# A change to a kernel

A Trainium2 kernel in raw Bass. Each change is traced through the code before it is run; then its result is given, and at the end why.

## The inputs

From the reference program:

~~~python
D_MODEL = 1024
BATCH = 1
SEQ = 512
DEPTH = 2
N_MEM = 256
EPS = 1e-6
SC_WIDTH = D_MODEL // 2
SC_GROUPS = 8
CONV_K = 3
POOL_WIDTH = D_MODEL // 2
POOL_WINDOWS = (2, 4, 8, 16)
POOL_GROUP = POOL_WIDTH // len(POOL_WINDOWS)
EVEN_IN = 3 * SC_WIDTH + POOL_WIDTH
EVEN_MIX = SC_WIDTH + POOL_WIDTH
ML_HEADS = 4
ML_HEAD_DIM = 128
ML_WIDTH = ML_HEADS * ML_HEAD_DIM
ML_CHUNK = 64
MLA_HEADS = 8
QK_NOPE = 64
QK_ROPE = 32
V_DIM = 64
Q_LORA = 384
KV_LORA = 256
MLA_WIDTH = MLA_HEADS * V_DIM
Q_BLOCK = 128
ROPE_THETA = 10000.0
ODD_SIZES = (ML_WIDTH, ML_WIDTH, ML_WIDTH, ML_WIDTH, 2 * ML_HEADS, Q_LORA, KV_LORA, QK_ROPE)
ODD_SPLIT = tuple(int(v) for v in np.cumsum(ODD_SIZES)[:-1])
ODD_IN = sum(ODD_SIZES)
ODD_MIX = ML_WIDTH + MLA_WIDTH
XA_HEADS = 4
XA_HEAD_DIM = 128
XA_WIDTH = XA_HEADS * XA_HEAD_DIM
FFN_HIDDEN = ((8 * D_MODEL + 3 * 256 - 1) // (3 * 256)) * 256
N_EVEN = (DEPTH + 1) // 2
N_ODD = DEPTH // 2
D_MIX = D_MODEL
N_DIRS = 2
DN_HEADS = 4
DN_DK = 128
def setup_inputs(seed=0):
    out = dict(first_inputs(seed))
    for name, value in second_inputs(seed + 1).items():
        if name != "x":
            out[name + "_2"] = value
    return out
def setup_inputs(seed=0):
    import zlib
    import numpy as np
    out = dict(_drawn_inputs(seed))
    spreads = {}
    factors = {'norm_xattn_g': 4.639,
     'mem_norm_g': 3.179,
     'od_q_norm_g': 8.0,
     'od_kv_norm_g': 6.548,
     'ffn1_norm_2': 3.444,
     'dn_norm_2': 19.439,
     'hy_f_freq_2': 8.0,
     'hy_norm_2': 13.217,
     'ffn2_norm_2': 5.882,
     'final_norm_2': 8.42}
    for name, (base, spread) in spreads.items():
        noise = np.random.default_rng([zlib.crc32(name.encode()), seed]).standard_normal(out[name].shape)
        drawn = base * np.exp(spread * noise) if base else spread * noise
        out[name] = __import__('jax').numpy.asarray(drawn.astype(out[name].dtype))
    for name, factor in factors.items():
        out[name] = (out[name] * factor).astype(out[name].dtype)
    return out
~~~

## The kernel

This version passes the check below. Parts that the changes do not touch are left out, as marked.

~~~python
from contextlib import ExitStack
import numpy as np
import concourse.bass as bass
from concourse import mybir
ALU = mybir.AluOpType
ACT = mybir.ActivationFunctionType
AX = mybir.AxisListType
F32 = mybir.dt.float32
F32R = mybir.dt.float32r
P = 128
S = 512
TC = S // P
D = 1024
KD = D // P
# ... lines 15 to 21 left out
NEG = -1e30
# ... lines 23 to 37 left out
        self.nb, self.kc, self.upb, self.bpu = nb, kc, upb, bpu
        self.layer, self.step = layer, step
# ... lines 40 to 45 left out
def linear(name, nblocks, kc, upb=1, bpu=1, out="fm", **kw):
# ... lines 47 to 96 left out
    for st in stages:
        st.plain = plain
        st.late = st.kind == "norm" and st.src == "X"
        st.own, st.early = st.n, 0
        if st.kind in ("norm", "rms"):
# ... lines 102 to 106 left out
        st.opens = st.kind == "linear" and prev is not None and prev.late
# ... lines 108 to 111 left out
        elif st.kind not in ("silu_qk", "rope", "net", "prep"):
            scaled = False
        prev = st
        st.next_unit = u
        st.u0, st.b0, st.h0, st.nrm, st.ffn, st.sq0 = u, b, h, norms, ffns, squares
        st.nth = seen.get(st.kind, 0)
# ... lines 118 to 137 left out
    for n, st in enumerate(hyenas):
        st.nrm_hy = n
    for st in stages:
        st.n_blocks = b
        st.last = st.kind == "linear" and st.u0 + st.nu == u
    return stages, u
def unit_fm(w, cols, ks):
    part = w[:, cols].reshape(-1, P, len(cols))[ks]
    part = part.transpose(1, 0, 2).reshape(P, -1)
    return np.pad(part, ((0, 0), (0, TILES * P - part.shape[1])))
def units_plain(w, kc=None):
    kc = w.shape[0] // P
# ... lines 150 to 163 left out
    for st in stages:
# ... lines 165 to 230 left out
    at, out = 0, {}
# ... lines 232 to 250 left out
    out, at = {}, 0
# ... lines 252 to 281 left out
    at, where = 0, {}
# ... lines 283 to 311 left out
def const_columns():
    ident = np.eye(P, dtype=np.float32)
# ... lines 314 to 317 left out
    mask = np.where(idx[None, :] > idx[:, None], NEG, 0.0)
# ... lines 319 to 327 left out
    parts = {"ident": ident, "invcnt": invcnt.reshape(P, -1), "mask": mask, "tri": tri, "rot": rot, "freq": freq[idx % half][:, None]}
    at, where = 0, {}
# ... lines 330 to 333 left out
def build(nc, wall, xT, memT, params, consts, pos, poolw, params2, consts2, feats, decays, mats, filters, out):
# ... lines 335 to 340 left out
    with ctx:
# ... lines 342 to 358 left out
        def sem(name):
            return ctx.enter_context(nc.semaphore(name))
        X = place("X", [P, KD, S])
# ... lines 362 to 372 left out
        CON = place("CON", [P, n_const])
# ... lines 374 to 388 left out
        EV_YA = put("EV_YA", [P, 4, S])
# ... lines 390 to 404 left out
        OZ = put("OZ", [P, 18, S])
        MV = put("MV", [P, TC, S])
        QM = put("QM", [96, 8, S])
        KM = put("KM", [96, 8, S])
        VM = put("VM", [P, TC, S])
        MPT = OZ[:, 12:17, :].rearrange("p a b -> p (a b)")
        QR = put("QR", [P, 2, S])
        MP = place("MP", [P, TC, S], at=put.at[0] - 4 * 2 * S)
        MS = place("MS", [P, 3, TC], at=put.at[0] + 4 * 2 * S)
# ... lines 414 to 429 left out
        DEST = {"XQ": XQ, "OZ": OZ, "MV": MV, "QM": QM, "KM": KM, "VM": VM, "QR": QR}
        ident = CON[:, ccol["ident"][0]:ccol["ident"][0] + P]
        mask = CON[:, ccol["mask"][0]:ccol["mask"][0] + P]
# ... lines 433 to 435 left out
        ident4 = ident.unsqueeze(1).to_broadcast([P, TC, P])
# ... lines 437 to 439 left out
        ACC = ctx.enter_context(nc.psum_tensor("ACC", [P, 4, S], F32))
        MIX = ctx.enter_context(nc.psum_tensor("MIX", [P, 4, S], F32))
# ... lines 442 to 450 left out
        t_ready = sem("t_ready")
        h_hi = sem("h_hi")
        h_ready = sem("h_ready")
# ... lines 454 to 481 left out
        out_done = sem("out_done")
        pos_landed = sem("pos_landed")
        angle_ready = sem("angle_ready")
        rope_tables = sem("rope_tables")
        rotated = sem("rotated")
        rope_done = sem("rope_done")
# ... lines 488 to 493 stand in the diff
        ma_copied = sem("ma_copied")
        ma_out = sem("ma_out")
        ml_turned = sem("ml_turned")
        ml_abs = sem("ml_abs")
        ml_log = sem("ml_log")
        ml_ls = sem("ml_ls")
# ... lines 500 to 598 left out
                self.eng, self.sem, self.n = eng, s, 0
            def __call__(self, ins):
                self.n = self.n + 1
                ins.then_inc(self.sem, 1)
                self.eng.wait_ge(self.sem, self.n)
        def in_period(st, i):
            per = 2 * st.bpu
# ... lines 606 to 611 stand in the diff
        pcol2, n_par2 = param2_columns()
        ccol2, cvals2 = const2_columns()
        PAR2 = place("PAR2", [P, n_par2], at=mem_at)
        CON2 = place("CON2", [P, cvals2.shape[1]], at=mem_at + (4 * n_par2 + 31) // 32 * 32)
        assert 4 * (n_par2 + cvals2.shape[1]) + 32 < 4 * KD * M_MEM
        negs = CON2[:, ccol2["negs"][0]:ccol2["negs"][0] + 2 * P].rearrange("p (d n) -> p d n", d=2)
# ... lines 618 to 671 left out
        for n, (at, w) in pcol2.items():
            pcol[n] = (at, w)
        COFF = [0, 512, 1024, 896]
        block = ctx.enter_context(nc.Block())
        @block.sync
        def _(sp):
            sp.dma_start(X[:], xT).then_inc(x_landed, 16)
# ... lines 679 to 718 left out
            sp.dma_start(out, X[:]).then_inc(out_done, 16)
# ... lines 720 to 768 left out
        def _(pe):
# ... lines 770 to 773 left out
            def pe_linear(st):
# ... lines 775 to 777 left out
                def period(i):
                    upp = 2 * st.upb
                    bpp = 2 * st.bpu
                    for j in in_period(st, i):
                        b = i * bpp + (st.b0 + j)
                        pair = (st.b0 + j) % 2
# ... lines 784 to 787 left out
                        for q in range(st.upb):
# ... lines 789 to 794 left out
                            if first_block and not tcs:
                                for k in ks:
                                    pe.wait_ge(h_ready, st.hin + k + 1)
                                    for m in range(2):
                                        c0 = (t0 + 2 * k + m) * P
                                        last = three(ACC[:, 2 * pair + m, :], WH[slot][:, c0:c0 + P], WL[slot][:, c0:c0 + P],
                                                     HH[:, k, :], HL[:, k, :], k == 0, k == st.kc - 1)
                            elif tcs:
                                for tc in range(tcs):
                                    if second_block and tc == 2:
                                        late_scale(st.norm)
                                    for k in ks:
                                        if tc == 0 and not st.whole:
                                            pe.wait_ge(h_ready, st.hin + k + 1)
                                        o = ACC[:, 2 * pair:2 * pair + 2, :].rearrange("p a (b n) -> p (a b) n", b=2)[:, tc]
# ... lines 810 to 813 left out
                            else:
                                for m in range(1 if st.half and isinstance(i, int) and i * bpp + j == st.nb - 1 else 2):
                                    if second_block and m == 1:
                                        late_scale(st.norm)
                                    for k in ks:
# ... lines 819 to 823 left out
                                        last = three(ACC[:, 2 * pair + m, 0:width],
# ... lines 825 to 873 left out
            def pe_xattn(st):
                o = st.nth * XH
                def scores(h):
                    if h == 0:
                        pe.wait_ge(block_done, st.b0)
                    if h >= 2:
                        pe.wait_ge(xs_exp, o + h - 1)
                    for tc in range(TC):
                        dst = ACC[:, 2 * (h % 2):2 * (h % 2) + 2, :].rearrange("p a (b n) -> p (a b) n", b=2)[:, tc]
                        mm = pe.matmul(dst, XQ[:, h, tc * P:tc * P + P], XK[:, h, :], start=True, stop=True)
                    mm.then_inc(xs_scores, 1)
                def turn(h):
                    pe.wait_ge(xs_probs, o + h + 1)
                    if h >= 1:
                        pe.wait_ge(xs_copied, o + h)
                    for mc in range(MC):
                        for tc in range(TC):
                            mm = pe.transpose(MIX[:, mc, tc * P:tc * P + P],
                                              XP[:, h % 2, tc, mc * P:mc * P + P], ident)
                    mm.then_inc(xs_turned, 1)
                def output(h):
                    pe.wait_ge(xs_copied, o + h + 1)
                    if h >= 2:
                        pe.wait_ge(t_ready, st.h0 + h - 1)
                    for mc in range(MC):
                        mm = pe.matmul(MIX[:, 2 + h % 2, :], XV[:, mc, h * P:h * P + P], XPT[:, h % 2, mc, :],
                                       start=(mc == 0), stop=(mc == MC - 1))
                    mm.then_inc(xs_out, 1)
# ... lines 902 to 908 left out
                output(XH - 1)
            def pe_prep(st):
                L = st.layer
                if st.step == 2:
# ... lines 913 to 919 left out
                    for tc in range(TC):
                        mm = pe.transpose(MIX[:, 3, 16 * tc:16 * tc + 16], DZ[0:16, 4, tc * P:tc * P + P], ident[0:16, 0:16])
# ... lines 922 to 936 left out
            def pe_delta(st):
# ... lines 938 to 941 left out
                def sums_of_g(h):
                    to = ACC[:, 0:2] if h % 2 == 0 else MIX[:, 2:4]
# ... lines 944 to 946 left out
                    for d in range(2):
                        for c in range(TC):
                            mm = pe.matmul(to[:, d, c * P:c * P + P], g8[:, c, 4 * d + h:4 * d + h + 1].to_broadcast([P, P]),
                                           tri if d == 0 else triT, start=True, stop=True)
                    mm.then_inc(dn_gb, 1)
                def products(h):
                    if h:
                        pe.wait_ge(dn_at, 4 * L + h)
                    for c in range(TC):
                        cs = slice(c * P, c * P + P)
                        mm = pe.matmul(ACC[:, 2 + c // 2, 256 * (c % 2):256 * (c % 2) + 256], DQ[:, 4 + h, cs],
                                       DQ[:, h:h + 5:4, cs], start=True, stop=True)
                    mm.then_inc(dn_kq, 1)
                def turn(h):
                    if h == 0:
                        pe.wait_ge(silu_done, 2 * L + 2)
                    else:
                        pe.wait_ge(dn_kv, 4 * L + h)
                    for c in range(TC):
                        pe.transpose(MIX[:, 0, c * P:c * P + P], DQ[:, 4 + h, c * P:c * P + P], ident)
                        mm = pe.transpose(MIX[:, 1, c * P:c * P + P], DQ[:, 8 + h, c * P:c * P + P], ident)
                    mm.then_inc(dn_tok, 1)
                def left(p, a, lev):
# ... lines 970 to 977 left out
                    for d in range(2):
                        for c in range(TC):
                            mm = pe.matmul(ACC[:, 2 * a + d, c * P:c * P + P], DT[:, h, d, c, :], XI[:, d, TC * h + c, :], start=True, stop=True)
                    mm.then_inc(dn_y, 1)
                def right(p, a, lev):
                    h = 2 * p + a
                    pe.wait_ge(dn_yc, 8 * L + 4 * p + 2 * lev + a + 1)
                    if lev == 0:
                        for d in range(2):
                            for c in range(TC):
                                mm = pe.matmul(ACC[:, 2 * a + d, c * P:c * P + P], XIT[:, d, TC * h + c, :], YS[:, a, d, c, :], start=True, stop=True)
                        mm.then_inc(dn_t, 1)
                def right_turned(p, a, lev):
# ... lines 991 to 993 left out
                    for d in range(2):
                        for c in range(TC):
                            mm = pe.matmul(ACC[:, 2 * a + d, c * P:c * P + P], YS[:, a, d, c, :], XIT[:, d, TC * h + c, :], start=True, stop=True)
                    mm.then_inc(dn_t, 1)
                def keys_solved(p, a):
# ... lines 999 to 1001 left out
                    for d in range(2):
                        for c in range(TC):
                            mm = pe.matmul(ACC[:, 2 * a + d, c * P:c * P + P], KG[:, a, d, c, :], XIT[:, d, TC * h + c, :], start=True, stop=True)
# ... lines 1005 to 1034 left out
                def output(p, s):
                    at = (s, TC - 1 - s)
                    if p and s == 0:
                        pe.wait_ge(dn_oc, 4 * L + 2)
                    if s:
                        for d in range(2):
                            for a in range(2):
                                h, b, cs = 2 * p + a, 2 * d + a, slice(at[d] * P, at[d] * P + P)
                                qe = E1[:, h, cs] if d == 0 else DQ[:, h, cs]
                                pe.matmul(MIX[:, 2 + a, cs], ST[:, (s - 1) % 2, b, :], qe, start=False, stop=False, skip_group_check=True)
                    pe.wait_ge(dn_ub, 8 * L + 4 * p + s + 1)
                    for d in range(2):
                        for a in range(2):
                            h, b, cs = 2 * p + a, 2 * d + a, slice(at[d] * P, at[d] * P + P)
                            mm = pe.matmul(MIX[:, 2 + a, cs], UB[:, b, :], AT[:, h, d, at[d], :], start=(s == 0 and d == 0),
                                           stop=(s == TC - 1), skip_group_check=True)
                    if s == TC - 1:
                        mm.then_inc(dn_o, 1)
                sums_of_g(0)
                sums_of_g(1)
                turn(0)
                products(0)
                sums_of_g(2)
                turn(1)
                products(1)
                sums_of_g(3)
                turn(2)
                products(2)
                turn(3)
# ... lines 1064 to 1082 left out
                output(0, 0)
# ... lines 1084 to 1087 left out
                output(0, 1)
# ... lines 1089 to 1093 left out
                output(0, 2)
# ... lines 1095 to 1098 left out
                output(0, 3)
# ... lines 1100 to 1103 left out
                for s in range(TC):
# ... lines 1105 to 1107 left out
                    output(1, s)
# ... lines 1109 to 1132 left out
            def pe_hyena(st):
# ... lines 1134 to 1136 left out
                def spectrum(n, a, b):
                    for fc, bank in ((0, ACC), (1, MIX)):
# ... lines 1139 to 1144 left out
                for o in range(2):
                    n = 2 * L + o
                    pe.wait_ge(hy_wo, 16 * (n + 1))
                    for q in range(4):
# ... lines 1149 to 1153 left out
                        for back in range(2):
                            first = 1 - back + p + 2 * P * kc
                            mm = pe.matmul(ACC[:, 2 * (q % 2) + back, :], HD[:, first:first + 2 * P - 1:2],
# ... lines 1157 to 1164 left out
                    for q in range(4):
                        p, kc = q // 2, q % 2
                        for m in range(4):
                            first = p + 2 * P * kc
                            mm = pe.transpose(ACC[:, q, m * P:m * P + P], HY[:, m, first:first + 2 * P - 1:2], ident)
# ... lines 1170 to 1181 left out
                            if fc:
                                mm.then_inc(hy_y, 1)
            def pe_mla(st):
                pe.wait_ge(block_done, st.b0)
                for m in range(2):
                    pe.matmul(MIX[:, m, :], rot, QR[:, m, :], start=True, stop=True).then_inc(rotated, 1)
# ... lines 1188 to 1213 stand in the diff
                    for kc in range(TC):
                        mm = pe.matmul(MIX[rows, 3, kc * P:S], VM[:, kc, 64 * h:64 * h + 64],
                                       MPT[:, 1280 * (h % 2) + COFF[kc]:1280 * (h % 2) + COFF[kc] + S - kc * P],
# ... lines 1217 to 1227 stand in the diff
                mm.then_inc(ml_turned, 1)
                pe.wait_ge(ml_ls, 1)
                for j in range(TC):
                    for i in range(j + 1):
                        mm = pe.matmul(MIX[:, 1, 4 * j:4 * j + 4], tri if i == j else ONES[:], LL[:, i, :],
                                       start=(i == 0), stop=(i == j))
                mm.then_inc(ml_f, 1)
                pe.wait_ge(ml_af, 1)
                for tc in range(TC):
                    pe.transpose(MIX[0:4, 2, tc * P:tc * P + P], LA[:, tc, :], ident)
                    mm = pe.transpose(MIX[0:4, 3, tc * P:tc * P + P], LF[:, tc, :], ident)
                mm.then_inc(ml_rows, 1)
                pe.wait_ge(ml_rowsm, 1)
                for tc in range(TC):
                    mm = pe.transpose(MIX[:, 0, 4 * tc:4 * tc + 4], LR[:, 3, tc * P:tc * P + P], ident[0:4, 0:4])
                mm.then_inc(ml_mcol, 1)
                pe.wait_ge(ml_em, 1)
                def head(h):
                    if h:
                        pe.wait_ge(ml_decay, h)
                    pe.matmul(MIX[:, 0, :], ident[0:4, h:h + 1].to_broadcast([4, P]), LR[:, 2, :], start=True, stop=True)
                    pe.matmul(MIX[:, 1, :], ident[0:4, h:h + 1].to_broadcast([4, P]), LR[:, 2, :], start=True, stop=False)
                    pe.matmul(MIX[:, 1, :], mask, ident4, start=False, stop=True).then_inc(ml_bcast, 1)
                    if h:
                        pe.wait_ge(ml_sw, h)
                    for kc in range(TC):
                        a, n = COFF[kc], S - kc * P
                        mm = pe.matmul(ACC[:, a // S, a % S:a % S + n], OZ[:, 4 + h, kc * P:kc * P + P],
                                       OZ[:, h, kc * P:S], start=True, stop=True)
                    mm.then_inc(ml_scores, 1)
                def sums(h):
                    pe.wait_ge(ml_sw, h + 1)
                    for tc in range(TC):
                        for kc in range(tc + 1):
                            a = COFF[kc] + (tc - kc) * P
# ... lines 1263 to 1266 left out
                    for kc in range(TC):
                        mm = pe.matmul(MIX[:, 3, kc * P:S], MV[:, kc, h * P:h * P + P],
                                       LW[:, h % 2, COFF[kc]:COFF[kc] + S - kc * P], start=(kc == 0), stop=(kc == TC - 1),
# ... lines 1270 to 1297 left out
        def _(act):
            step = Steps(act, act_step)
            def split_hi(n, add, i):
# ... lines 1301 to 1305 left out
                act.activation(WH[n % 2][:], RAW[n % 2][:], ACT.Copy).then_inc(w_hi, 1)
            def act_linear(st):
                def period(i):
                    for j in in_period(st, i):
                        b = i * (2 * st.bpu) + (st.b0 + j)
                        pair = (st.b0 + j) % 2
# ... lines 1312 to 1318 left out
                        if st.feeds and b < st.b0 + st.nb - 1:
                            c = 2 * (b - st.b0)
                            if st.feeds.early:
                                act.wait_ge(unit_done, st.u0)
                                hi_chunks(st.feeds.h0, range(c + 2), first=c)
# ... lines 1324 to 1329 left out
                        if st.out in ("conv5", "conv3"):
                            act.wait_ge(block_done, b + 1)
                            for m in range(2):
                                ch = i * 4 + (2 * (st.first + j) + m)
                                dst = DEST[st.dest][:, bass.ds(ch, 1), :].rearrange("p a n -> p (a n)")
                                if st.out == "conv5":
                                    a = act.activation(dst, CVT[:, j, m, :], ACT.Copy,
                                                       scale=PAR2[:, bass.ds(ch + (pcol[f"conv5{st.layer}"][0] + 24), 1)])
                                else:
                                    a = act.activation(dst, CVT[:, j, m, :], ACT.Identity,
                                                       scale=PAR2[:, bass.ds(ch + (pcol[f"conv3{st.layer}"][0] + 12), 1)],
                                                       bias=PAR2[:, bass.ds(ch + pcol[f"conv3b{st.layer}"][0], 1)])
                            a.then_inc(cv_center, 1)
                        if st.out == "even" and j == 0:
# ... lines 1344 to 1346 left out
                            act.activation(EV_GC[:], ACC[:, 2 * pair, :], ACT.Copy).then_inc(ev_gc, 1)
                periods(act, st, period)
            def hi_chunks(h0, dests, width=S, first=0):
                for c, d in list(enumerate(dests))[first:]:
                    act.wait_ge(t_ready, h0 + c + 1)
                    act.activation(HH[:, d, 0:width], T[:, (h0 + c) % 2, 0:width], ACT.Copy).then_inc(h_hi, 1)
            def square(st, c):
                if st.sq0 + c >= 2:
                    act.wait_ge(sq_used, st.sq0 + c - 1)
                src = {"X": X, "Z": OZ, "HY": HY}[st.src]
# ... lines 1357 to 1370 left out
            def act_root(st):
                act.wait_ge(sq_used, st.sq0 + st.n)
                act.activation(RN[:, 0, :], MIX[:, 0, 0:TC], ACT.Sqrt, bias=EPSC[:], scale=1.0 / (P * st.n)).then_inc(root_ready, 1)
            def act_norm(st):
                if not st.late:
                    act_squares(st)
                    act_root(st)
                    hi_chunks(st.h0, range(st.d0, st.d0 + st.n))
# ... lines 1379 to 1383 left out
                hi_chunks(st.h0, range(st.n), first=st.early)
# ... lines 1385 to 1391 left out
            def act_even(st):
                hi_chunks(st.h0, range(8))
            def act_xattn(st):
                o = st.nth * XH
                for h in range(XH):
# ... lines 1397 to 1399 left out
                    for tc in range(TC):
                        src = ACC[:, 2 * (h % 2):2 * (h % 2) + 2, :].rearrange("p a (b n) -> p (a b) n", b=2)[:, tc]
                        a = act.activation(XP[:, h % 2, tc, :], src, ACT.Exp, bias=XS[:, h % 2, 0, tc:tc + 1],
# ... lines 1403 to 1406 left out
                    if h >= 2:
                        hi_chunks(st.h0 + h - 2, [h - 2])
                copy_turned(st, XH - 1)
                hi_chunks(st.h0 + XH - 2, [XH - 2, XH - 1])
            def copy_turned(st, h):
# ... lines 1412 to 1415 left out
                act.activation(XPT[:, h % 2, :, :], MIX[:, 0:2, :], ACT.Copy).then_inc(xs_copied, 1)
            def act_mem(st):
                if st.nth == 0:
                    act_mem_norm(st)
                hi_chunks(st.h0, range(KD), M_MEM)
            def act_mem_norm(st):
# ... lines 1422 to 1428 left out
                act.activation(RN[:, 0, 0:MC], MIX[:, 0, 0:MC], ACT.Sqrt, bias=EPSC[:], scale=1.0 / D).then_inc(mem_root, 1)
# ... lines 1430 to 1434 left out
            def act_prep(st):
# ... lines 1436 to 1444 left out
                if st.step == 3:
# ... lines 1446 to 1449 left out
                    act.activation(GL[:, 2], GL[:, 1], ACT.Exp, scale=-1.0)
                    act.activation(GL[:, 4, 0, :], PAR2[:, pcol[f"alog{L}"][0]:pcol[f"alog{L}"][0] + 8], ACT.Exp).then_inc(dn_ge, 1)
                    act.wait_ge(dn_ge, 4 * L + 2)
                    act.activation(GL[:, 6], GL[:, 0], ACT.Ln)
                    act.activation(GL[:, 5], GL[:, 2], ACT.Ln, bias=ONES[:, 0:1]).then_inc(dn_ge, 1)
# ... lines 1455 to 1458 left out
                if st.step == 5:
                    act.wait_ge(dn_gc, 2 * L + 2)
                    for k in range(3):
                        a = act.activation(GT[:, 3 + k], GT[:, k], ACT.Exp)
                    a.then_inc(dn_ge, 1)
            def act_delta(st):
# ... lines 1465 to 1467 left out
                def decays(h):
                    o = 4 * L + h
                    sums = ACC[:, 0:2] if h % 2 == 0 else MIX[:, 2:4]
                    act.wait_ge(dn_dg, o + 1)
                    act.activation(DT[:, h], DT[:, h], ACT.Exp).then_inc(dn_dt, 1)
                    if h >= 2:
                        act.wait_ge(dn_qe, o - 1)
                    act.activation(E1[:, h, :], sums[:, 0, :], ACT.Exp)
                    act.activation(T[:, h % 2, :], sums[:, 1, :], ACT.Exp).then_inc(dn_e1, 1)
                def copy_tokens(h):
# ... lines 1478 to 1480 left out
                    act.activation(DQ[:, 4 + h:9 + h:4, :], MIX[:, 0:2, :], ACT.Copy).then_inc(dn_kv, 1)
                def grown_keys(p, a):
# ... lines 1483 to 1487 left out
                    for d in range(2):
                        for c in range(TC):
                            k = act.activation(KG[:, a, d, c, :], DQ[:, 4 + h, c * P:c * P + P], ACT.Copy, scale=EG[:, d, c, h:h + 1])
                    k.then_inc(dn_kgd, 1)
                def copy_left(p, a, lev):
                    act.wait_ge(dn_y, 8 * L + 4 * p + 2 * lev + a + 1)
                    act.activation(YS[:, a].rearrange("p d c n -> p d (c n)"), ACC[:, 2 * a:2 * a + 2, :], ACT.Copy).then_inc(dn_yc, 1)
                def copy_keys(p, a):
                    act.wait_ge(dn_uw, 4 * L + 2 * p + a + 1)
                    act.activation(WT[:, 2 * p + a].rearrange("p d c n -> p d (c n)"), ACC[:, 2 * a:2 * a + 2, :], ACT.Copy,
                                   scale=-1.0).then_inc(dn_wt, 1)
                def copy_values(p, s):
# ... lines 1500 to 1502 left out
                    act.activation(SQ[:, 0, :], MIX[:, 0, :], ACT.Copy).then_inc(dn_ub, 1)
                def copy_out(p):
                    act.wait_ge(dn_o, 2 * L + p + 1)
                    for a in range(2):
                        act.activation(DQ[:, 8 + 2 * p + a, :], MIX[:, 2 + a, :], ACT.Copy).then_inc(dn_oc, 1)
# ... lines 1508 to 1543 left out
                hi_chunks(st.h0, range(4))
# ... lines 1545 to 1548 left out
            def act_hyena(st):
                L = st.layer
                split_hi(st.next_unit, 0, 0)
                for o in range(2):
                    n = 2 * L + o
                    for k in range(2):
                        for fc, bank in ((0, ACC), (1, MIX)):
# ... lines 1556 to 1558 left out
                            act.activation(T[:], bank[:, 1:4:2, :], ACT.Copy).then_inc(hy_odd, 1)
                        if k == 0:
                            act.wait_ge(hy_zt, n + 1)
                            act.activation(ZT, ACC[:], ACT.Copy).then_inc(hy_ztc, 1)
            def act_rope(st):
                act.wait_ge(angle_ready, 1)
                act.activation(SIN[:], ANG[:, 2, :], ACT.Sin)
                act.activation(COS[:], ANG[:, 3, :], ACT.Sin).then_inc(rope_tables, 1)
            def act_mla(st):
# ... lines 1568 to 1593 stand in the diff
                act.wait_ge(act_step, 1)
                act.activation(LT[:, 2, :], LT[:, 1, :], ACT.Ln, bias=ONES[:, 0:1]).then_inc(ml_log, 1)
                act.activation(OZ[:, 8:12, :], OZ[:, 8:12, :], ACT.Sigmoid).then_inc(ml_sig, 1)
                act.wait_ge(ml_mcol, 1)
                act.activation(LN[:, 0, :], MIX[:, 0, 0:16], ACT.Exp).then_inc(ml_em, 1)
                for h in range(4):
                    act.wait_ge(ml_bcast, h + 1)
                    if h:
                        act.wait_ge(ml_sw, h)
                    for kc in range(TC):
                        a, n = COFF[kc], S - kc * P
                        d = act.activation(LE[:, a:a + P], MIX[:, 1, kc * P:kc * P + P], ACT.Exp, bias=LA[:, kc, h:h + 1])
                        if n > P:
                            act.activation(LE[:, a + P:a + n], MIX[:, 0, (kc + 1) * P:S], ACT.Exp, bias=LA[:, kc, h:h + 1])
# ... lines 1608 to 1613 left out
                hi_chunks(st.h0, range(4))
# ... lines 1615 to 1626 left out
        def _(v):
# ... lines 1628 to 1631 left out
            def dve_linear(st):
# ... lines 1633 to 1638 left out
                def period(i):
                    if not (st.opens and isinstance(i, int) and i == 0):
                        step.n = i * per + n0
                    for j in in_period(st, i):
                        b = i * (2 * st.bpu) + (st.b0 + j)
                        pair = (st.b0 + j) % 2
# ... lines 1645 to 1655 left out
                        two = ACC[:, 2 * pair:2 * pair + 2, :]
                        off = i * (2 * st.bpu) + j
                        if st.out in ("conv5", "conv3"):
# ... lines 1659 to 1661 left out
                            v.tensor_tensor(CVT[:, j], two, scale2, ALU.mult).then_inc(block_done, 1)
                            v.wait_ge(cv_center, cv)
                            for k in taps:
                                for m in range(2):
                                    ch = i * 4 + (2 * (st.first + j) + m)
                                    sh = k - mid
                                    to = slice(max(0, -sh), S - max(0, sh))
                                    fr = slice(max(0, sh), S - max(0, -sh))
                                    w = PAR2[:, bass.ds(ch + (pcol[f"{st.out}{st.layer}"][0] + 12 * k), 1)]
                                    dst = DEST[st.dest][:, bass.ds(ch, 1), to].rearrange("p a n -> p (a n)")
# ... lines 1672 to 1677 left out
                        elif st.out == "fm" and st.half and isinstance(off, int) and off == st.nb - 1:
                            v.tensor_tensor(DEST[st.dest][:, 2 * off, :], two[:, 0, :], scale, ALU.mult).then_inc(block_done, 1)
                        elif st.out == "fm" and st.scaled:
                            v.tensor_tensor(DEST[st.dest][:, bass.ds(off * 2, 2), :], two, scale2, ALU.mult).then_inc(block_done, 1)
                        elif st.out == "fm":
                            v.tensor_copy(DEST[st.dest][:, bass.ds(off * 2, 2), :], two).then_inc(block_done, 1)
                        elif st.out == "fm_mem":
                            v.tensor_copy(XK[:, bass.ds(off * 2, 2), :], two[:, :, 0:M_MEM]).then_inc(block_done, 1)
                        elif st.out == "tm_mem":
                            v.tensor_copy(XV[:, :, bass.ds(off * 256, 256)],
                                          ACC[:, 2 * pair, :].rearrange("p (b n) -> p b n", b=2)).then_inc(block_done, 1)
                        elif st.out == "tm" and st.scaled:
                            v.tensor_tensor(DEST[st.dest][:, :, bass.ds(off * 256, 256)],
                                            two.rearrange("p a (b n) -> p (a b) n", b=2),
                                            RN[:, 4, :].unsqueeze(2).to_broadcast([P, TC, 256]), ALU.mult).then_inc(block_done, 1)
                        elif st.out == "tm":
                            v.tensor_copy(DEST[st.dest][:, :, bass.ds(off * 256, 256)],
                                          two.rearrange("p a (b n) -> p (a b) n", b=2)).then_inc(block_done, 1)
                        elif st.out == "nope":
                            dst = DEST[st.dest][0:64, 4 * off:4 * off + 4, :].rearrange("p (m e) n -> p m e n", e=2)
                            v.tensor_copy(dst[:, :, 0, :], two[0:64])
                            v.tensor_copy(dst[:, :, 1, :], two[64:128]).then_inc(block_done, 1)
                        elif st.out == "resid":
                            x2 = X[:, bass.ds(off * 2, 2), :]
                            v.scalar_tensor_tensor(x2, two, st.scale, x2, ALU.mult, ALU.add).then_inc(block_done, 1)
# ... lines 1703 to 1706 left out
                        elif st.out == "ffn":
                            f = i * 2 + (st.ffn * KF + j)
                            v.tensor_tensor(SG[:], two[:, 0, :], scale, ALU.mult).then_inc(gate_ready, 1)
                            if not (isinstance(i, int) and f < 2):
                                v.wait_ge(hid_ready, f - 1)
                            v.tensor_tensor(T[:, j, :], two[:, 1, :], scale, ALU.mult).then_inc(block_done, 1)
# ... lines 1713 to 1719 left out
                        elif st.out == "even" and j == 0:
                            v.wait_ge(ev_gc, i + 1)
                            v.tensor_tensor(EV_U[:], two[:, 1, :], scale, ALU.mult).then_inc(block_done, 1)
# ... lines 1723 to 1729 left out
                        elif st.out == "even":
                            ya, one = EV_YA[:, bass.ds(i, 1), :], scale.unsqueeze(1)
                            step(v.tensor_tensor(ya, two[:, 0:1, :], one, ALU.mult))
                            step(v.tensor_tensor(ya, ya, EV_CV[:].unsqueeze(1), ALU.mult))
                            v.tensor_tensor(EV_XB[:, bass.ds(i, 1), :], two[:, 1:2, :], one, ALU.mult).then_inc(block_done, 1)
# ... lines 1735 to 1764 left out
            def late_chunks(st, first, end):
                for c in range(first, end + 1):
                    if c < end:
                        if st.h0 + c >= 2:
                            v.wait_ge(h_ready, st.h0 + c - 1)
                        v.tensor_scalar(T[:, (st.h0 + c) % 2, :], X[:, c, :], par(st.gain, c), None, ALU.mult).then_inc(t_ready, 1)
# ... lines 1771 to 1773 left out
            def dve_norm(st):
# ... lines 1775 to 1786 left out
                src = {"X": X, "Z": OZ, "HY": HY}[st.src]
# ... lines 1788 to 1791 left out
            def dve_rms(st):
# ... lines 1793 to 1795 left out
                for c in range(KD):
                    step(v.scalar_tensor_tensor(X[:, c, :], X[:, c, :], par(st.gain, c), MIX[:, 1, :], ALU.mult, ALU.mult))
# ... lines 1798 to 1833 left out
            def dve_xattn(st):
                o = st.nth * XH
                def maximum(h):
                    v.wait_ge(xs_scores, o + h + 1)
                    src = ACC[:, 2 * (h % 2):2 * (h % 2) + 2, :].rearrange("p a (b n) -> p (a b) n", b=2)
                    step(v.tensor_reduce(XS[:, h % 2, 2, :], src, AX.X, ALU.max))
# ... lines 1840 to 1878 left out
            def dve_mla(st):
# ... lines 1880 to 1883 left out
                v.tensor_tensor(SQ[0:32, 0, :], T[0:32, 0, :], T[0:32, 1, :], ALU.add).then_inc(rope_done, 1)
                v.wait_ge(rope_done, 1)
                for m in range(2):
                    step(v.tensor_tensor(T[:, 0, :], QR[:, m, :], COS[:], ALU.mult))
                    step(v.tensor_tensor(T[:, 1, :], MIX[:, m, :], SIN[:], ALU.mult))
                    for j in range(4):
                        r = slice(32 * j, 32 * j + 32)
                        a = v.tensor_tensor(QM[64:96, 4 * m + j, :], T[r, 0, :], T[r, 1, :], ALU.add)
# ... lines 1892 to 1900 stand in the diff
                    step(v.reciprocal(MS[:, 2, :], MS[:, 1, :]))
                    for tc in range(TC):
                        a = v.tensor_scalar(MP[:, tc, 0:P * (tc + 1)], MP[:, tc, 0:P * (tc + 1)], MS[:, 2, tc:tc + 1], None, ALU.mult)
                    a.then_inc(ma_probs, 1)
                    v.wait_ge(ma_probs, h + 1)
                def pair(c):
# ... lines 1907 to 1922 stand in the diff
                v.wait_ge(ml_turned, 1)
                step(v.tensor_tensor(LG[:], MIX[:, 0, 0:32].rearrange("p (a b) -> p a b", a=TC),
                                     bias.unsqueeze(1).to_broadcast([P, TC, 8]), ALU.add))
                f, i = LG[:, :, 4:8], LG[:, :, 0:4]
                v4 = lambda ap: ap.rearrange("p (a b) -> p a b", a=TC)
                v.scalar_tensor_tensor(v4(LT[:, 0, :]), f, -1.0, f, ALU.mult, ALU.max).then_inc(ml_abs, 1)
# ... lines 1929 to 1942 left out
                for h in range(4):
# ... lines 1944 to 1947 left out
                    v.scalar_tensor_tensor(LW[:, h % 2, :], ACC[:].rearrange("p a b -> p (a b)")[:, 0:1280], float(P) ** -0.5,
# ... lines 1949 to 2020 left out
            def dve_delta(st):
# ... lines 2022 to 2027 left out
                kq = ACC[:, 2:4, :].rearrange("p a (b s n) -> p (a b) s n", b=2, s=2)
                def differences(h):
                    sums = ACC[:, 0:2, :] if h % 2 == 0 else MIX[:, 2:4, :]
# ... lines 2031 to 2061 left out
                def corner(tile, a, h, d, rows, cols):
                    return v.tensor_scalar(tile[rows, d, TC * h:TC * h + TC, cols],
                                           ACC[rows, 2 * a + d, :].rearrange("p (c n) -> p c n", c=TC)[:, :, cols], -1.0, None, ALU.mult)
# ... lines 2065 to 2171 left out
            def dve_hyena(st):
                L = st.layer
                def combine(n, fc, dst):
                    bank = (ACC, MIX)[fc]
# ... lines 2176 to 2192 left out
                for o in range(2):
                    n = 2 * L + o
                    for q in range(4):
# ... lines 2196 to 2198 left out
                        step(v.tensor_tensor(a, ACC[:, 2 * (q % 2), :], DEC[:, q % 2, 0, :], ALU.mult))
                        step(v.tensor_tensor(b, ACC[:, 2 * (q % 2) + 1, :], DEC[:, q % 2, 1, :], ALU.mult))
# ... lines 2201 to 2265 left out
~~~

## The check

Each version is built for the chip and then run in the instruction-level simulator with its race detector on. The run must end, and the outputs must be finite and agree with the reference within bounds. A version can fail by a data race, a semaphore race, a deadlock, NaN or inf, wrong values, a read of memory that it has not written, or a refusal by the build. The simulator fills memory that was never written with NaN and refuses most reads of bytes that still belong to an earlier tile. The race detector takes semaphore waits and drains, with what follows from them, as order. Queue order serves between TensorE's matmuls and transposes, except in the row-tile case below; on another engine it does not order a compute instruction's write after an earlier compute instruction's read, whatever the distance. It also counts as data races, when nothing orders them, two engines on one PSUM bank and 32-partition quadrant, reads included; two matmuls from different row tiles of one tiling mode into one bank and quadrant; and two Pool instructions in which different Q7 cores both read or both write the same 16 partitions, the cores being counted from each operand's start partition. A wait on an engine's compute instruction covers its earlier compute instructions. Most reads of SBUF or PSUM bytes last written under another tensor's name are refused, padding included.

## Change 1, to the kernel above

~~~diff
--- before.py
+++ after.py
@@ -488,6 +488,7 @@
         kr_spread = sem("kr_spread")
         ma_scores = sem("ma_scores")
         ma_max = sem("ma_max")
+        ma_freed = sem("ma_freed")
         ma_exp = sem("ma_exp")
         ma_probs = sem("ma_probs")
         ma_turned = sem("ma_turned")
@@ -606,6 +607,11 @@
             return range(min(per, st.nb - i * per) if isinstance(i, int) else per)
         def unit_of(st, i, j):
             return st.u0 + j, i * (2 * st.upb)
+        def causal_scores(h):
+            one, two = 2 * (h % 2), 2 * (h % 2) + 1
+            return [ACC[:, two, 384:512], MIX[:, 2, 0:256], ACC[:, two, 0:384], ACC[:, one, :]]
+        def causal_turned(kc):
+            return [MIX[:, 0, :], MIX[:, 1, 0:384], MIX[:, 0, 0:256], MIX[:, 1, 384:512]][kc]
         def done_after(st, i, j):
             n, add = unit_of(st, i, (j // st.bpu + 1) * st.upb)
             return n + add
@@ -1188,26 +1194,34 @@
                 pe.matmul(MIX[0:32, 2, :], rot[0:32, 0:32], OZ[0:32, 17, :], start=True, stop=True).then_inc(rotated, 1)
                 def scores(h):
                     if h == 0:
+                        pe.wait_ge(rope_done, 2)
+                        pe.wait_ge(kr_spread, 1)
+                    if h == 4:
                         pe.wait_ge(rope_done, 3)
-                        pe.wait_ge(kr_spread, 1)
-                    else:
-                        pe.wait_ge(ma_exp, h)
-                    for tc in range(TC):
+                    if h >= 2:
+                        pe.wait_ge(ma_exp, h - 1)
+                    for tc in (3, 2, 0, 1):
                         n = P * (tc + 1)
-                        pe.matmul(ACC[:, tc, 0:n], QM[:, h, tc * P:tc * P + P], KM[:, h, 0:n], start=True, stop=False)
-                        mm = pe.matmul(ACC[:, tc, n - P:n], ident, mask, start=False, stop=True)
-                    mm.then_inc(ma_scores, 1)
+                        if tc == 1 and h:
+                            pe.wait_ge(ma_freed, h)
+                        to = causal_scores(h)[tc]
+                        pe.matmul(to, QM[:, h, tc * P:tc * P + P], KM[:, h, 0:n], start=True, stop=False)
+                        mm = pe.matmul(to[:, n - P:n], ident, mask, start=False, stop=True)
+                        if tc < 2:
+                            mm.then_inc(ma_scores, 1)
                 def turn(h):
                     pe.wait_ge(ma_probs, h + 1)
                     if h:
-                        pe.wait_ge(ma_copied, h)
-                    for kc in range(TC):
-                        for tc in range(kc, TC):
-                            at = COFF[kc] + (tc - kc) * P
-                            mm = pe.transpose(MIX[:, at // S, at % S:at % S + P], MP[:, tc, kc * P:kc * P + P], ident)
-                    mm.then_inc(ma_turned, 1)
+                        pe.wait_ge(ma_copied, 3 * h)
+                    for kcs in ((0,), (1, 3), (2,)):
+                        if kcs == (2,):
+                            pe.wait_ge(ma_copied, 3 * h + 1)
+                        for kc in kcs:
+                            for tc in range(kc, TC):
+                                mm = pe.transpose(causal_turned(kc)[:, (tc - kc) * P:(tc - kc) * P + P], MP[:, tc, kc * P:kc * P + P], ident)
+                        mm.then_inc(ma_turned, 1)
                 def output(h):
-                    pe.wait_ge(ma_copied, h + 1)
+                    pe.wait_ge(ma_copied, 3 * h + 3)
                     if h >= 2 and h % 2 == 0:
                         pe.wait_ge(t_ready, st.h0 + h // 2)
                     rows = slice(64 * (h % 2), 64 * (h % 2) + 64)
@@ -1217,11 +1231,14 @@
                                        start=(kc == 0), stop=(kc == TC - 1), skip_group_check=True)
                     mm.then_inc(ma_out, 1)
                 scores(0)
-                for h in range(8):
+                scores(1)
+                turn(0)
+                for h in range(1, 8):
                     if h < 7:
                         scores(h + 1)
                     turn(h)
-                    output(h)
+                    output(h - 1)
+                output(7)
             def pe_mlstm(st):
                 for tc in range(TC):
                     mm = pe.transpose(MIX[:, 0, 8 * tc:8 * tc + 8], OZ[32:40, 17, tc * P:tc * P + P], ident[32:40, 32:40])
@@ -1568,26 +1585,33 @@
                 act.wait_ge(rope_done, 1)
                 act.activation(KM[64:96, :, :], SQ[0:32, 0, :].unsqueeze(1).to_broadcast([32, 8, S]), ACT.Copy).then_inc(kr_spread, 1)
                 for h in range(8):
-                    act.wait_ge(ma_max, h + 1)
                     if h:
-                        act.wait_ge(ma_turned, h)
-                        copy_causal(st, h - 1)
+                        copy_causal(h - 1, 0)
+                        copy_causal(h - 1, 1)
+                        act.wait_ge(ma_turned, 3 * h)
                     else:
                         act.wait_ge(rope_done, 3)
-                    for tc in range(TC):
-                        a = act.activation(MP[:, tc, 0:P * (tc + 1)], ACC[:, tc, 0:P * (tc + 1)], ACT.Exp, bias=MS[:, 0, tc:tc + 1],
+                    act.wait_ge(ma_max, h + 1)
+                    for tc in (1, 3, 2, 0):
+                        a = act.activation(MP[:, tc, 0:P * (tc + 1)], causal_scores(h)[tc], ACT.Exp, bias=MS[:, 0, tc:tc + 1],
                                            scale=96.0 ** -0.5, accum_out=MS[:, 1, tc:tc + 1])
+                        if tc == 1:
+                            a.then_inc(ma_freed, 1)
                     a.then_inc(ma_exp, 1)
-                    if h >= 2 and h % 2 == 0:
+                    if h:
+                        copy_causal(h - 1, 2)
+                    if h >= 3 and h % 2:
                         hi_chunks(st.h0 + h // 2 - 1, [4 + h // 2 - 1])
-                act.wait_ge(ma_turned, 8)
-                copy_causal(st, 7)
+                for part in range(3):
+                    copy_causal(7, part)
                 hi_chunks(st.h0 + 3, [7])
-            def copy_causal(st, h):
-                if h >= 2:
+            def copy_causal(h, part):
+                act.wait_ge(ma_turned, 3 * h + part + 1)
+                if h >= 2 and part == 0:
                     act.wait_ge(ma_out, h - 1)
-                act.activation(MPT[:, 1280 * (h % 2):1280 * (h % 2) + 1280],
-                               MIX[:, 0:3, :].rearrange("p a b -> p (a b)")[:, 0:1280], ACT.Copy).then_inc(ma_copied, 1)
+                at = 1280 * (h % 2) + (0, 512, 1024)[part]
+                act.activation(MPT[:, at:at + (512, 512, 256)[part]], MIX[:, (0, 1, 0)[part], 0:(512, 512, 256)[part]], ACT.Copy)\
+                    .then_inc(ma_copied, 1)
             def act_mlstm(st):
                 act.wait_ge(ml_abs, 1)
                 act.activation(LT[:, 1, :], LT[:, 0, :], ACT.Exp, scale=-1.0).then_inc(act_step, 1)
@@ -1892,9 +1916,11 @@
                     a.then_inc(rope_done, 1)
                     v.wait_ge(rope_done, m + 2)
                 def maximum(h):
-                    v.wait_ge(ma_scores, h + 1)
-                    for tc in range(TC):
-                        step(v.tensor_reduce(MS[:, 2, tc:tc + 1], ACC[:, tc, 0:P * (tc + 1)], AX.X, ALU.max))
+                    v.wait_ge(ma_scores, 2 * h + 1)
+                    for tc in (3, 2, 0, 1):
+                        if tc == 1:
+                            v.wait_ge(ma_scores, 2 * h + 2)
+                        step(v.tensor_reduce(MS[:, 2, tc:tc + 1], causal_scores(h)[tc], AX.X, ALU.max))
                     v.tensor_scalar(MS[:, 0, :], MS[:, 2, :], -96.0 ** -0.5, None, ALU.mult).then_inc(ma_max, 1)
                 def probs(h):
                     v.wait_ge(ma_exp, h + 1)
@@ -1907,16 +1933,21 @@
                     v.wait_ge(ma_out, 2 * c + 2)
                     v.wait_ge(h_ready, st.h0 + c - 1)
                     v.tensor_copy(T[:, (st.h0 + c) % 2, :], MIX[:, 3, :]).then_inc(t_ready, 1)
+                def pair_lo(c):
                     v.wait_ge(h_hi, st.h0 + c + 1)
                     v.tensor_tensor(HL[:, 4 + c, :], T[:, (st.h0 + c) % 2, :], HH[:, 4 + c, :], ALU.subtract).then_inc(h_ready, 1)
                 maximum(0)
                 for h in range(8):
                     probs(h)
+                    if h >= 5 and h % 2:
+                        pair_lo((h - 5) // 2)
+                    if h >= 3 and h % 2:
+                        pair((h - 3) // 2)
                     if h < 7:
                         maximum(h + 1)
-                    if h >= 2 and h % 2 == 0:
-                        pair(h // 2 - 1)
                 pair(3)
+                pair_lo(2)
+                pair_lo(3)
             def dve_mlstm(st):
                 bias = PAR[:, pcol["gbias"][0]:pcol["gbias"][0] + 8]
                 LGf = LG[:].rearrange("p a b -> p (a b)")
~~~

### Trace

1. Hunks in order.
   - A new semaphore `ma_freed`.
   - `causal_scores(h)` gives tc3 ACC bank 2(h%2), tc2 and tc0 columns 0:384 and 384:512 of the next ACC bank, and tc1 MIX bank 2 columns 0:256. `causal_turned(kc)` uses MIX banks 0 and 1.
   - PE: scores run in order 3,2,0,1 with two `ma_scores` increments a head. Turns come in three parts with three `ma_turned` increments. The two old waits on `ma_copied` become multiples of three, one for 3h+1 is added before kc2, and outputs run one head late.
   - ACT: exp order is 1,3,2,0, `ma_freed` follows tc1, and the copy is in three parts.
   - DVE: the maxima follow the new places. `pair` is split into `pair` and `pair_lo`, and both are moved.

2. Shapes. Widths are 128(tc+1): tc0 `384:512` is 128, tc1 is 256, tc2 is 384, tc3 is 512. The mask slice `to[:, n - P:n]` gives 0:128, 128:256, 256:384 and 384:512, all inside. Turned blocks are (4-kc)·128 wide: 512, 384, 256, 128. The copies put bank 0 at MPT 0, bank 1 at 512 and bank 0's 256 columns at 1024. COFF is [0, 512, 1024, 896]; bank 1 columns 384:512 land at 896, which is kc3. The layout agrees with `output`.

3. Does tc0's `start=True` damage tc2 in the same bank? The PSUM page of the Trainium skill says the flag clears bits over the whole bank, not data. Both tc2 matmuls, the mask add included, are issued before tc0's first, and matmuls complete in order. No later accumulation onto tc2 needs its bits. kc1 and kc3 share bank 1 only as transposes, which do not accumulate. Values stand.

4. Start of the heads. `scores(0)` now waits `rope_done` 2 instead of 3. Increment 1 follows the key rope and 2 follows m=0, which fills QM heads 0 to 3; `scores(4)` waits 3. Heads 1, 2 and 3 need only m=0. KM rows 64:96 come under `kr_spread` 1. DVE may still read MIX bank 1 for m=1 while PE writes ACC and MIX 2, which are other banks. The `MIX[0:32, 2, :]` product belongs to the key rope before increment 1 (its own line is left out). MP starts at `put.at[0] - 4 * 2 * S`, on QR, so exp(0) must not pass the QR reads: `act.wait_ge(rope_done, 3)` remains.

5. Reuse of score banks. scores(2) waits `ma_exp` 1, so exp(0), and max(0) before it, are finished with ACC 0 and 1. scores(7) waits `ma_exp` 6, exp(5), same parity. MIX 2 is single: `pe.wait_ge(ma_freed, h)` means tc1's exp of head h-1 has been read, and ACT had waited `ma_max`, so DVE is finished as well. DVE reads MIX 2 only after `ma_scores` 2h+2; its first three reads need 2h+1, given after tc3, tc2 and tc0. While ACT goes on with tc3,2,0 of head h, PE and DVE work in the other ACC pair and MIX 2. No bank is shared there.

6. Turn banks. turn(0): `ma_turned` 1 after kc0, 2 after kc1 and kc3, then wait `ma_copied` 1, kc2 into bank 0, count 3. ACT part 0 waits 1, part 1 waits 2, part 2 waits 3. Part 1 reads bank 1 while kc2 writes bank 0. turn(1) waits `ma_copied` 3; turn(7) waits 21. These match the copies of the previous head.

7. Can exp(h) overwrite MP too early? ACT waits `ma_turned` 3h before it: all transposes of h-1 are complete. Those transposes waited `ma_probs`, so the DVE scaling is over too. MS row 1 is rewritten only after `ma_max` h+1, which follows probs(h-1); MS row 0 is rewritten after `ma_exp`. Row 2 is guarded by the retained `v.wait_ge(ma_probs, h + 1)` and by `step`, still four per maximum.

8. MPT has two halves. copy(h,0) for h≥2 waits `ma_out` h-1, the output of head h-2; parts 1 and 2 follow on ACT. output(h) waits `ma_copied` 3h+3. For h=7 that is 24, and 8·3 increments exist.

9. Cycle check, middle trip. In PE trip 3, scores(4) needs `ma_exp` 3 and `ma_freed` 4. exp(3) needs max(3) and `ma_turned` 9; turn(2)'s kc2 needs copy(2,0), which needs `ma_out` 1, issued in PE trip 1. After exp(3), ACT does copy(2,2), then `hi_chunks` waits t_ready h0+1. DVE gives it in `pair(0)` after probs(3), needing `ma_out` 2: output(1) waits `ma_copied` 6 and follows turn(2), which copy(2,0) has released. ACT goes on to copy(3,0), needing `ma_out` 2. output(2) then finds t_ready h0+1.

10. Trips 5 and 7. exp(5) depends on scores(5) and turn(4), issued before output(4), which waits `pair(1)`. `pair(1)` needs output(3), placed after turn(4). `pair_lo(0)` before it needs h_hi h0+1 from ACT trip 3. Trip 7: copy(6,0) needs `ma_out` 5, PE trip 5; `pair_lo(1)` needs h_hi h0+2 from trip 5; `pair(2)` needs `ma_out` 6, output(5) of trip 6. turn(7)'s kc2 waits 22, copy(7,0), after ACT's chunk 2, whose t_ready is `pair(2)`. output(6) waits t_ready h0+3, then output(7), `pair(3)`, chunk 3. Nothing circles.

11. Does the split of `pair` let T be overwritten? `pair(2)` rewrites chunk 0's slot and waits h_ready h0+1, reached by `pair_lo(0)` in trip 5. `pair(3)` waits h0+2, reached by `pair_lo(1)`. `pair_lo` waits h_hi, which ACT gives after t_ready, so its read of T is ordered after the write. HH destinations are 4,5,6 at h=3,5,7, then 7.

12. MIX 3: `pair(c)` reads after `ma_out` 2c+2; the next even output waits its t_ready, and the odd one is behind it on PE. The following mLSTM writes MIX 0 after output(7) waited `ma_copied` 24, so copy(7,2) has left the bank.

13. Operands: ACT and DVE read PSUM fp32 and write SBUF; the matmuls use the same SBUF operands. All changed counters have one producer engine. The total of semaphores is in left-out lines; one is added.

14. No fault is found. The riskiest access is tc1's write to the single-buffered MIX bank 2 while exp of the previous head runs; `pe.wait_ge(ma_freed, h)` closes it. The expectation is a clean run, with remaining doubt about the interlocked PE, ACT and DVE order and the left-out lines.

Verdict before the run: it passes the check (chance of passing: 88 in 100).

### Result

The version passed the check. It also gave the right result on a Trainium2 chip.

## Why change 1 passed

A near version failed with a data race:

~~~text
RaceCondition: Single-core race (core 0)
READ(HH_50) without proper synchronization with prior op WRITE(HH_50) which is Activation instruction #291, but this READ is only synchronized with Activation instructions through #290.
Prior Instruction I-14016 : ACT Activation wait:S[t_ready]>=60 out=[dt.float32r@HH_50_set+3072:[[4096, 128], [1, 512]]] in=[dt.float32@T_63_set+512:[[1024, 128], [1, 512]], 0, 1, 0] func=ActivationFunctionType.Copy  update:S[h_hi]++1
[cut]
~~~

From that version to this one:

~~~diff
--- before.py
+++ after.py
@@ -1605,5 +1605,5 @@
                 for part in range(3):
                     copy_causal(7, part)
-                hi_chunks(st.h0 + 2, [6, 7])
+                hi_chunks(st.h0 + 3, [7])
             def copy_causal(h, part):
                 act.wait_ge(ma_turned, 3 * h + part + 1)
~~~

The easiest break is the count of `h_hi` at the tail. ACT's loop already splits pairs 0, 1 and 2 at h = 3, 5, 7 into HH 4, 5, 6, so only pair 3 is left: `hi_chunks(st.h0 + 3, [7])`. Four increments then meet the four `pair_lo` waits, h0+1 to h0+4.

The near version ended with `hi_chunks(st.h0 + 2, [6, 7])`, which writes HH 6 a second time. The message fits: HH offset 3072 is 6·512, T offset 512 is slot 1, and `t_ready` 60 is h0+3, so h0 is 57. Instruction #291 is likely the duplicate and #290 the last `copy_causal(7, 2)`. DVE is ordered through that copy, since `pair(3)` waits `ma_out` 8 and `output(7)` waits `ma_copied` 24. Its `pair_lo(2)` waits only `h_hi` h0+3, given by the loop's first write of HH 6. The message does not name the reader; `pair_lo(2)` is likely.

By the code, the surplus increment would also let `pair_lo(3)` pass at h0+4 before HH 7 is written (no message shows this). The deciding rule, that a wait covers an engine only through the instruction whose increment meets it, comes from the check and the message.

The trace in hindsight. The forecast was right. No step's conclusion proves false. Step 5 is loose in one sentence: while ACT runs tc3, tc2 and tc0 of head h, only PE can be at work on the next head's scores, since DVE waits in `probs(h)` for `ma_exp` h+1 before `maximum(h + 1)`; that no bank is shared still holds. Step 11 decided it for the region of the near fault: "HH destinations are 4,5,6 at h=3,5,7, then 7" recounts correctly, one write per chunk. It did not set the four `h_hi` increments against the four `pair_lo` waits, though step 10 used h0+1 and h0+2 of them correctly. Steps 9 and 10 recount without a cycle. Step 14 chose MIX bank 2 as the riskiest access; `pe.wait_ge(ma_freed, h)` does close it, but no run shows it removed. Step 4's remark on the key rope's MIX bank 2 read and step 13's semaphore total rested on left-out lines; the pass settles both for the check.

To carry over. When chunk work is moved between the trips of a loop, or between its trips and its tail, list every chunk the loop and the tail now produce, and match the producer's increments one for one with the consumer's waits. A chunk done twice both rewrites a buffer and shifts every later wait.
